# A change to a kernel

A Trainium2 kernel in raw Bass. Each change is traced through the code before it is run; then its result is given, and at the end why.

## The inputs

From the reference program:

~~~python
D_MODEL = 1024
BATCH = 1
SEQ = 1024
DEPTH = 2
RG_WIDTH = D_MODEL // 2
RG_BLOCKS = 8
RG_BLOCK = RG_WIDTH // RG_BLOCKS
CONV_WIDTH = 4
RG_C = 8.0
GLA_HEADS = 4
GLA_VDIM = D_MODEL // 2
GLA_KDIM = GLA_VDIM // 2
GLA_HK = GLA_KDIM // GLA_HEADS
GLA_HV = GLA_VDIM // GLA_HEADS
GLA_LOWRANK = 16
GLA_GATE_TAU = 16.0
GLA_CHUNK = 64
EVEN_IN = 2 * RG_WIDTH + 2 * GLA_KDIM + 2 * GLA_VDIM + GLA_LOWRANK
MIX_WIDTH = RG_WIDTH + GLA_VDIM
FOX_HEADS = 16
FOX_HD = D_MODEL // FOX_HEADS
FOX_BLOCK = 128
ODD_IN = 4 * D_MODEL + FOX_HEADS
D_FF = 4 * D_MODEL
N_EVEN = (DEPTH + 1) // 2
N_ODD = DEPTH // 2
ALPHA = (2 * DEPTH) ** 0.25
BETA = (8 * DEPTH) ** -0.25
LN_EPS = 1e-5
RMS_EPS = 1e-6
DEPTH_2 = 1
D_MIX = D_MODEL
D_A = D_MIX // 2
D_B = D_MIX - D_A
HEADS_A = 4
HEAD_DIM_A = D_A // HEADS_A
HEADS_B = 8
CHUNK = 128
CONV_B_WIDTH = 31
D_FF_2 = 2816
CONV_F_WIDTH = 3
D_IN = 2 * D_A + 2 * D_B
DEEPNORM_ALPHA = (2.0 * DEPTH_2) ** 0.25
_first_inputs = second_inputs
def setup_inputs(seed=0):
    out = dict(first_inputs(seed))
    for name, value in second_inputs(seed + 1).items():
        if name != "x":
            out[name + "_2"] = value
    return out
def setup_inputs(seed=0):
    import zlib
    import numpy as np
    out = dict(_drawn_inputs(seed))
    spreads = {}
    factors = {'ev_conv_b': 2.803,
     'ev_rg_ba': 44.453,
     'ev_rg_bx': 31.743,
     'ev_gla_w_up': 2.748,
     'ev_gla_b_up': 8.0,
     'ev_gla_norm_g': 6.141,
     'od_b_f': 32.28,
     'od_q_norm_g': 8.0,
     'od_k_norm_g': 8.0,
     'mlp_b1': 3.722,
     'mlp_b2': 2.675,
     'ln1_g_2': 2.69}
    for name, (base, spread) in spreads.items():
        noise = np.random.default_rng([zlib.crc32(name.encode()), seed]).standard_normal(out[name].shape)
        drawn = base * np.exp(spread * noise) if base else spread * noise
        out[name] = __import__('jax').numpy.asarray(drawn.astype(out[name].dtype))
    for name, factor in factors.items():
        out[name] = (out[name] * factor).astype(out[name].dtype)
    return out
~~~

## The kernel

This version passes the check below. Parts that the changes do not touch are left out, as marked.

~~~python
from contextlib import ExitStack, contextmanager
import numpy as np
import concourse.bass as bass
from concourse import mybir
F32 = mybir.dt.float32
F32R = mybir.dt.float32r
ALU = mybir.AluOpType
ACT = mybir.ActivationFunctionType
P = 128
D = 1024
SEQ = 1024
HALF = 512
# ... lines 13 to 27 left out
class Tally:
# ... lines 29 to 36 left out
    def wait_at(self, k):
# ... lines 38 to 41 left out
        elif self.per == 0:
# ... lines 43 to 84 left out
class Plan:
# ... lines 86 to 89 left out
        self.after = {}
        self.raw_last = {}
    def add(self, name, count, tiles, items, lead=0):
# ... lines 93 to 96 left out
        if items == 0:
            ph["first"] = []
            for j, (_, last, slot, _) in enumerate(tiles):
                before = last_by_slot.get(slot)
                if before is not None:
                    ph["first"].append(before)
                elif slot == 0:
                    ph["first"].append(("w_ready", self.tiles))
                else:
                    ph["first"].append(("gemm_done", self.slot_need.get(slot, 0)))
# ... lines 107 to 109 left out
            self.order.append(ph)
# ... lines 111 to 120 left out
        for j, (_, last, slot, _) in enumerate(tiles):
            before = self.slot_need.get(slot, 0) - self.items + lead
            if slot in last_by_slot:
                free.append(last_by_slot[slot] + 1)
                first.append(last_by_slot[slot] + 1)
            else:
                own = [t[1] for t in tiles if t[2] == slot][-1]
                free.append(own + 1 - items)
                first.append(before)
            last_by_slot[slot] = last
        for j in range(T):
            r = j % NRAW
            before = self.raw_last.get(r, -1) + 1 - self.tiles
            if j >= NRAW:
                raws.append(j - NRAW + 1)
            else:
                own = max(q for q in range(T) if q % NRAW == r)
                raws.append(max(before, own + 1 - T) if count > 1 else before)
        ph["free"], ph["first"], ph["raws"] = free, first, raws
        for slot, last in last_by_slot.items():
            self.slot_need[slot] = self.items + (count - 1) * items + last + 1
        self.items += count * items
        for j in range(T):
            self.raw_last[j % NRAW] = self.tiles + (count - 1) * T + j
        self.tiles += count * T
        self.phases[name] = ph
        self.order.append(ph)
    def claim(self, slots):
        for s in slots:
            self.slot_need[s + 1] = self.items
NSLOT, NRAW = 9, 2
RES_DVE = {1: 4, 2: 4, 3: 4, 4: 0, 5: 2}
RESID_STEPS = (1, 3, 5, 7)
FL_SLOT = 9
def res_dve(n):
    return sum(RES_DVE[i] for i in range(1, n + 1))
def res_pool(n):
    return NT + NT * n - res_dve(n)
def transposition_order():
    norm = lambda n: ([("u", n, 0, k) for k in range(NK)] + [("x", n, i) for i in range(4)] +
                      [("u", n, 1, k) for k in range(NK)])
    gate = lambda g: [("g", g, i) for i in range(2)]
    out = [("u", 0, h, k) for h in range(2) for k in range(NK)] + gate(0) + gate(1)
    out += norm(1) + norm(2) + gate(2) + gate(3) + norm(3) + norm(4)
    out += [("w", 0), ("s", 0)] + [(s, h, i) for h in range(2) for s in "cd" for i in range(4)] + norm(5)
    return out + [("x", 6, i) for i in range(4)]
BY_BLOCK = [[(4 * h + t, m) for t in range(4) for m in range(2)] for h in range(2)]
BY_COLUMN = [[(4 * h + t, m) for m in range(2) for t in range(4)] for h in range(2)]
ORDER0 = [0, 2, 1, 3]
AT0 = {u: i for i, u in enumerate([0, 1, 4, 5, 8, 9, 10, 11, 2, 3, 6, 7, 12, 13, 14, 15])}
# ... lines 171 to 178 stand in the diff
T_AT = {key: i for i, key in enumerate(transposition_order())}
# ... lines 180 to 186 stand in the diff
    T_BEFORE.append(([k for k, j in T_AT.items() if j < _i and T_BANK[j] == T_BANK[_i]] or [None])[-1])
def build(nc, A, out):
    ctx = ExitStack()
    with ctx:
        base = 16512
        end = nc.sbuf_usable_end
        def at(name, shape, offset, dt=F32):
            size = int(np.prod(shape[1:])) * 4
            assert offset + size <= end, (name, offset + size, end)
            return nc.alloc_sbuf_tensor_at(name, shape, dt, offset=offset)
        KB = 1024
        X = at("X", [P, NT, D], base)
        UH = at("UH", [P, NK, SEQ], base + 32 * KB, F32R)
        UL = at("UL", [P, NK, SEQ], base + 64 * KB, F32R)
        o = base + 96 * KB
        PV_W = 768
        names = {}
        def small(name, shape, dt=F32):
            nonlocal o
            t = at(name, shape, o, dt)
            names[name] = o
            o += (int(np.prod(shape[1:])) * 4 + 31) // 32 * 32
            return t
        PV = small("PV", [P, PV_W])
        VEC = small("VEC", [P, 29 * NK])
        MOD = small("MOD", [P, 4, 24])
        IDENT = small("IDENT", [P, P])
        ONES = small("ONES", [P, P])
        BLK = small("BLK", [P, P])
        MASKC = small("MASKC", [P, P])
        CS = small("CS", [P, NK])
        EPSL = small("EPSL", [P, 1])
        EPSR = small("EPSR", [P, 1])
        QKG = small("QKG", [P, 2])
# ... lines 221 to 232 left out
        WH.append(at("WHF", [P, P], scr[3] + 64 * KB, F32R))
        WL.append(at("WLF", [P, P], scr[3] + 64 * KB + 512, F32R))
        WR.append(at("WRF", [P, P], scr[3] + 64 * KB + 512))
# ... lines 236 to 238 left out
        def S(name):
            if name not in sems:
                sems[name] = ctx.enter_context(nc.semaphore(name))
            return sems[name]
# ... lines 243 to 271 left out
        def tile_t(w, k0, starts):
            w_ = 256 // len(starts)
            return lambda it, r: [(view3(r, 4)[:, :, i * w_:(i + 1) * w_],
                                   w.rearrange("(k p) m -> p k m", p=P)[:, k0:k0 + 4, bass.ds(s(it), w_)])
                                  for i, s in enumerate(starts)]
        ev_in, ev_out = A["ev_w_in"][0], A["ev_w_out"][0]
        od_in, od_out = A["od_w_in"][0], A["od_w_out"][0]
        def plan_even():
# ... lines 280 to 283 left out
            plan.add("rg_first", 1, [(xr(0), 2, 0), (yr(0), 3, 1)], 8)
            plan.add("rg", 3, [(xr(1), 2, 0), (yr(1), 3, 1), (wo(0), 19, 2, row)], 24)
            plan.add("rg_last", 1, [(wo(3), 15, 0, row)], 16)
            q0, k0, v0, g0, z0 = 2 * RG, 2 * RG + 256, 2 * RG + 512, 2 * RG + 1024, 2 * RG + 1536
            slot = 0
            for p in range(2):
                I = 0
                tiles = []
                def t(src, last, gate=None):
                    nonlocal slot
                    tiles.append((src, last, slot % 3, gate))
# ... lines 295 to 311 left out
                plan.add(f"gla{p}", 1, tiles, I + 20)
        def plan_mlp(l):
            w1, w2 = A["mlp_w1"][l], A["mlp_w2"][l]
            tiles = []
            for i in range(4):
                tiles.append((tile_m(w1, lambda it, i=i: it * 512 + i * P), 12 + i, i))
            for t in range(2):
                gate = lambda r, t=t: (view3(r, 2), GROW[:, t * 512:(t + 1) * 512].unsqueeze(1).broadcast_to([P, 2, 512]))
                for q in range(2):
                    tiles.append((lambda it, r, q=q, t=t: [(view3(r, 2), rows2(w2, it * 4 + q * 2, 2, t * 512, 512))],
                                  16 + 4 * t + 3, 4 + 2 * t + q, gate))
            plan.add(f"mlp{l}", D_FF // 512, tiles, 24)
        odd_tiles, odd_at = [], {}
        def plan_odd():
            vg = lambda p: [lambda it, p=p: p * P + 2 * D, lambda it, p=p: p * P + 3 * D]
            def tile(name, p, src, last, gate=None):
                odd_at[name, p] = len(odd_tiles)
                slot = FL_SLOT if name == "fl" else (len(odd_tiles) + 1) % 4
                odd_tiles.append((src, last, slot, gate))
# ... lines 331 to 350 left out
            plan.add("odd", 1, odd_tiles, 0)
        def plan_spatial():
            w_in, w_out = A["w_in_2"], A["w_out_2"]
            tiles = []
            def tile(src, last):
                tiles.append((src, SP_AT[last], len(tiles) % 4))
            def rows(k0, mh, last):
                for k in (k0, k0 + 2):
                    tile(lambda it, r, k=k: [(view3(r, 2), rows2(w_out, k, 2, mh * 512, 512))], last)
# ... lines 360 to 369 left out
            for mh in range(2):
                rows(4, mh, ("y", 0, mh, 3))
            for mh in range(2):
                rows(0, mh, ("x", 1, mh, 3))
            for mh in range(2):
                rows(4, mh, ("y", 1, mh, 3))
            plan.add("sp", 1, tiles, len(SP_ITEMS))
        def plan_ffn():
# ... lines 378 to 382 left out
            plan.add("ffn", D_FF2 // 256, tiles, 24, lead=8)
# ... lines 384 to 471 left out
        VR, NMR = (at(n, [P, 16], s0 + 64640 + 64 * i) for i, n in enumerate(("VR", "NMR")))
        LBR, LBN = (at(n, [P, 4], s0 + 64768 + 32 * i) for i, n in enumerate(("LBR", "LBN")))
        BSX = [at(f"BSX{i}", [P, P], a) for i, a in enumerate((names["BLK"], names["MASKA"], names["IDENTR"], s0 + 64832))]
# ... lines 475 to 483 left out
        def _(pe):
# ... lines 485 to 500 left out
            def three(out, parts, signal=None):
                for i, (wh, wl, xh, xl) in enumerate(parts):
# ... lines 503 to 540 left out
            def out_item(b, tb, mh, parts, signal=None):
                o = PS[:, b * HALF:(b + 1) * HALF]
                x = slice((tb % 4) * P, (tb % 4 + 1) * P)
                for i, (wh, wl, xh, xl) in enumerate(parts):
# ... lines 545 to 548 left out
            def out_rows(rows, halves=(0, 1)):
                for h in halves:
                    for tb, mh in BY_BLOCK[h]:
                        c = slice(mh * HALF, (mh + 1) * HALF)
                        out_item(d_bank(), tb, mh, [(t[0][:, c], t[1][:, c], xh[:, half(h)], xl[:, half(h)])
                                                    for t, xh, xl in rows])
            def t_bank(key):
# ... lines 556 to 559 left out
                elif before is not None:
                    pe.wait_ge(S("t_free"), T_AT[before] + 1)
                return bank(T_BANK[i])
# ... lines 563 to 584 left out
            def ada_columns(sums, col):
                ada_sum.take()
                for i, s in enumerate(sums):
# ... lines 588 to 601 left out
            def mlp(l):
# ... lines 603 to 609 left out
                def down(quad, h, first, take=0):
                    banks = [d_bank() for _ in quad]
                    for q in range(2):
# ... lines 613 to 616 left out
                        for b, (tb, mh) in zip(banks, quad):
                            x = slice((tb % 4) * P, (tb % 4 + 1) * P)
                            t = tiles[4 + 2 * mh + q]
# ... lines 620 to 678 left out
            def even():
# ... lines 680 to 682 left out
                def xr_yr(ph, fresh=None):
                    t = []
                    for h in range(2):
                        for m in range(2):
                            if h == 0:
                                t.append(w_tile(ph, m))
# ... lines 689 to 799 left out
            def odd(fresh):
# ... lines 801 to 857 left out
                def fill(p, n, part):
                    if p > 7:
                        return
                    if n < 8 and n != 8:
                        if part == 0:
                            qk_piece(p, 2 * (n // 2), lo if n % 2 == 0 else hi)
                        elif n in (2, 4, 6):
                            sum_piece(p, n - 1)
                    elif n == 8:
# ... lines 867 to 889 left out
                def turn_probs(n):
# ... lines 891 to 894 left out
                    for s in range(tb + 1):
# ... lines 896 to 901 left out
                        elif s == tb:
# ... lines 903 to 922 left out
                def out_unit(p, i, banks=(7,)):
                    h = i // 8
                    tb, mh = BY_BLOCK[h][i % 8]
                    t = odd_tile("o", p)
                    c = slice(mh * HALF, (mh + 1) * HALF)
                    pe.wait_ge(S("od_ml"), 2 * p + h + 1)
                    pe.wait_ge(S("od_b7f"), 18 * p + 9 * h + max(1, i % 8 + 2 - len(banks)))
                    out_item(banks[i % len(banks)], tb, mh, [(t[0][:, c], t[1][:, c], MOH, MOL)], S("od_b7"))
# ... lines 931 to 969 left out
                        fill(p + 1, n, 1)
                        values(N)
                        if unit is not None:
                            out_unit(p - 1, unit + 1)
                odd_tile("o", 7)
                t_gate(3)
                turn_out(7, 0)
                pe.wait_ge(S("t_free"), T_AT["g", 3, 1] + 1)
                for i in range(8):
                    out_unit(7, i, (7, 4, 5, 6))
                turn_out(7, 1)
                for i in range(8, 16):
                    out_unit(7, i, (7, 4, 5, 6))
                pe.wait_ge(S("od_b7f"), 144)
                w_ready.skip(len(odd_tiles))
                t_u(3, 0, *range(NK))
            def spatial(fresh):
                ph, turn_w, turn_d = PH["sp"], [0], [0]
                def tile():
                    turn_w[0] += 1
                    return w_tile(ph, turn_w[0] - 1)
                def sp_d_bank():
                    d_free.take()
                    d_free.wait_at(2)
                    turn_d[0] += 1
                    return NA + (turn_d[0] - 1) % 2
                def t_conv(h, *ts):
                    if h:
                        a_free.wait_at(NA)
                    pe.wait_ge(S("sp_cx"), 4 * (h + 1))
                    for t in ts:
                        b = t_bank(("c", h, t))
                        for c in range(4):
                            mm = pe.transpose(b[:, c * P:(c + 1) * P], CX[:, c, t * P:(t + 1) * P], IDENT[:, :])
# ... lines 1004 to 1009 stand in the diff
                            mm = pe.transpose(b[:, t * P:(t + 1) * P], YT[:, t, c * P:(c + 1) * P], IDENT[:, :])
                        mm.then_inc(S("t_done"), 1)
                def mix(h):
                    pe.wait_ge(S("va_n"), h + 1)
                    for c in range(4):
                        b = sp_d_bank()
                        for t in range(4):
                            mm = pe.matmul(PS[:, b * HALF + t * P:b * HALF + (t + 1) * P],
                                           VS[:, 4 * h + t, c * P:(c + 1) * P], WST[:, c, :],
                                           start=(t == 0), stop=(t == 3), skip_group_check=True)
                        mm.then_inc(done, 1)
                def row_item(x, h, t, w, mh):
                    o = bank(sp_d_bank())
                    k = slice((4 * h + t) * P, (4 * h + t + 1) * P)
                    for c in range(4):
                        wh, wl = (i[:, (c % 2) * HALF:(c % 2 + 1) * HALF] for i in w[c // 2])
                        pe.matmul(o, x[:, c, k], wh, start=(c == 0), stop=False)
                        pe.matmul(o, x[:, 4 + c, k], wh, start=False, stop=False)
                        mm = pe.matmul(o, x[:, c, k], wl, start=False, stop=(c == 3))
                    mm.then_inc(done, 1)
                def t_mix():
                    pe.wait_ge(S("sp_in"), 16)
                    b = t_bank(("w", 0))
                    for hh in range(4):
                        mm = pe.transpose(b[:, hh * P:(hh + 1) * P], WSR[:, hh, :], IDENT[:, :])
                    mm.then_inc(S("t_done"), 1)
                def t_sums():
                    pe.wait_ge(S("wst_ready"), 1)
                    b = t_bank(("s", 0))
                    pe.matmul(b, ONES[:, :], WST[:, :, :].rearrange("p a b -> p (a b)"), start=True, stop=True)\
                        .then_inc(S("t_done"), 1)
                ag = {}
                d_free.wait_at(ND)
                for c0 in (0, 2):
                    for h in range(2):
                        for c in (c0, c0 + 1):
                            for m in range(2):
                                if h == 0:
                                    ag[m, c] = tile()
                                u_item(ag[m, c], h, fresh=fresh if c == m == 0 else None, b=sp_d_bank() if m else None)
                                i = 2 * c + m
                                if h == 0 and i == 0:
                                    t_rows(4, 0, 1)
                                elif h == 0 and i == 1:
                                    t_rows(4, 2, 3)
                                    t_u(4, 1, 0, 1)
                                elif h == 0 and i == 2:
                                    t_u(4, 1, 2, 3)
                                elif h == 0 and i == 3:
                                    t_u(4, 1, 4, 5, 6, 7)
                                    t_mix()
                        if (c0, h) == (0, 1):
                            t_sums()
                for c in range(4):
                    u_item(tile(), 0)
                pe.wait_ge(S("brow_in"), 16)
                v = []
                for p in range(2):
                    v.append((tile(), tile()))
                    for t in range(4):
                        token_item(*v[p], t, extra=BROW[0:1, 256 * p:256 * p + 256])
                for p in range(2):
                    for t in range(4, 8):
# ... lines 1073 to 1080 stand in the diff
                        t_back(0, 2 * c, 2 * c + 1)
                mix(1)
                pe.wait_ge(S("ys_ready"), 4)
                for mh in range(2):
# ... lines 1085 to 1090 stand in the diff
                    if h:
                        pe.wait_ge(S("sm_ready"), 8)
                    for mh in range(2):
                        if h == 0:
# ... lines 1095 to 1102 stand in the diff
                    for t in range(4):
                        row_item(UL, 1, t, w, mh)
                        i = 4 * mh + t
                        if 3 <= i < 7:
                            t_u(5, 0, 2 * i - 6, 2 * i - 5)
            def ffn(fresh):
                ph = PH["ffn"]
                slots = [(WH[t[2]], WL[t[2]]) for t in ph["tiles"]]
                def up(h, m, fresh=None):
                    if h == 0:
                        w_ready.take()
                    u_item(slots[m], h, fresh=fresh)
                def down_half(h, order):
                    h_ready.take(2)
                    if order == BY_BLOCK[h] and h == 0:
                        w_ready.take(2)
                    for i, (tb, mh) in enumerate(order):
                        if h == 0 and i % 4 == 0 and order == BY_COLUMN[0]:
                            w_ready.take()
                        t = slots[4 + mh]
                        out_item(d_bank(), tb, mh, [(t[0][:, k * HALF:(k + 1) * HALF], t[1][:, k * HALF:(k + 1) * HALF],
                                                     FH[:, k, half(h)], FL[:, k, half(h)]) for k in range(2)])
                up(0, 0, fresh)
                t_rows(5, 0, 1)
                up(0, 1)
                t_rows(5, 2, 3)
                t_u(5, 1, 0, 1)
                up(0, 2)
                t_u(5, 1, 2, 3)
                up(0, 3)
                t_u(5, 1, 4, 5, 6, 7)
                d_free.wait_at(ND)
                with rounds(pe, ph["count"] - 1, (w_ready, 6), (a_free, 8), (d_free, 16), (h_ready, 4)) as it:
                    for m in range(4):
# ... lines 1137 to 1154 left out
        def _(act):
# ... lines 1156 to 1179 left out
            def t_take(key):
                act.wait_ge(S("t_done"), T_AT[key] + 1)
                return bank(T_BANK[T_AT[key]])
# ... lines 1183 to 1208 left out
            for i, n in enumerate(("od_q_norm_g", "od_k_norm_g")):
# ... lines 1210 to 1387 left out
            def odd():
# ... lines 1389 to 1402 left out
                def evict(p, u):
# ... lines 1404 to 1412 left out
                    elif u % 2 == 0:
# ... lines 1414 to 1492 left out
                for p in range(8):
                    for n in range(16):
# ... lines 1495 to 1502 left out
                        elif n >= 9:
# ... lines 1504 to 1507 left out
                        elif n == 8:
# ... lines 1509 to 1529 left out
            def spatial():
# ... lines 1531 to 1544 left out
                def v_gelu(p, *ts):
                    for t in ts:
                        b = sp_bank(("v", p, t))
                        free(act.activation(VS[:, t, 256 * p:256 * p + 256], b[:, 0:256], ACT.Gelu))
                def v_std(h):
                    act.wait_ge(S("va_var"), h + 1)
                    act.activation(VR[:, :], MV[:, :, 1], ACT.Sqrt, bias=EPSL[:, :]).then_inc(S("va_std"), 1)
# ... lines 1552 to 1557 left out
                def conv_out(c0, h):
                    act.wait_ge(S("sp_tap"), CONV_B * (c0 + 4 * h + 2))
                    for c in (c0, c0 + 1):
                        act.activation(CX[:, c, :], bank(4 + c), ACT.Copy).then_inc(S("sp_cx"), 1)
# ... lines 1562 to 1582 left out
                        g, bb = pv("ln_b_g_2", c), pv("ln_b_b_2", c)
                        act.activation(UL[:, c, half(h)], b, ACT.Silu, bias=bb, scale=g)
                        act.activation(VS[:, c, :], b, ACT.Silu, bias=bb, scale=g)\
                            .then_inc(S("t_free"), 1)
                def round_mix(h):
                    for c in range(4):
                        act.wait_ge(S("sp_ty"), 4 * h + c + 1)
                        act.activation(UH[:, c, half(h)], UU[:, c, :], ACT.Copy).then_inc(S("smh"), 1)
                gates(0, 0)
                t_rows(4, 0, 1, 2, 3)
                t_u(4, 1, 0, 1)
                gates(1, 0)
                t_u(4, 1, 2, 3, 4, 5, 6, 7)
                act.activation(WST[:, :, :], t_take(("w", 0)).rearrange("p (h t) -> p h t", h=4), ACT.Copy)\
                    .then_inc(S("t_free"), 1)
                gates(0, 1)
                gates(1, 1)
                act.activation(TY[:, :, :], t_take(("s", 0)).rearrange("p (h t) -> p h t", h=4), ACT.Copy)\
                    .then_inc(S("t_free"), 1)
                gates(2, 0)
                gates(3, 0)
                gates(2, 1)
                gates(3, 1)
                u_gelu(0, 0)
                u_gelu(1, 0)
                conv_out(0, 0)
                u_gelu(2, 0)
                u_gelu(3, 0)
                act.wait_ge(S("x_ready"), res_pool(4))
                v_gelu(0, 0, 1, 2, 3)
                v_gelu(1, 0, 1)
                conv_out(2, 0)
                v_gelu(1, 2, 3)
                v_gelu(0, 4)
# ... lines 1617 to 1642 stand in the diff
                silus(1, 0, 1, 2, 3)
                gd.skip(len(SP_ITEMS))
                block_stds(0)
                t_u(5, 0, *range(NK))
            def ffn():
                fc = Tally(act, S("conv_ready"))
                fp = Tally(act, S("prod_ready"))
                block_stds(1)
                def evict(g, h, between={}):
                    for m in range(4):
                        b = a_bank()
                        if m == 0:
                            h_done.take(2)
                        ch = lambda n, r: PV[:, bass.ds(g * 2 + (pcol[n] + 44 * r + (m if m < 2 else 20 + m)), 1)]
                        act.activation(FZ[:, m, 2:2 + HALF], b, ACT.Copy)
                        free(act.activation(FY[:, m, :], b, ACT.Identity, bias=ch("conv_f_b_2", 0),
                                            scale=ch("conv_f_w_2", 2)))
                        for f, *args in between.get(m, []):
                            f(*args)
                    for m in range(2):
                        fc.take()
                        act.activation(FY[:, m, :], FY[:, m, :], ACT.Silu).then_inc(S("silu"), 1)
                    fc.skip(2)
                    for m in range(2):
                        fp.take()
                        act.activation(FH[:, m, half(h)], FY[:, m, :], ACT.Copy).then_inc(S("fh"), 1)
                evict(0, 0, {0: [(t_rows, 5, 0, 1)], 1: [(t_rows, 5, 2, 3), (t_u, 5, 1, 0, 1)], 2: [(t_u, 5, 1, 2, 3)],
                             3: [(t_u, 5, 1, 4, 5, 6, 7)]})
                with rounds(act, D_FF2 // 256 - 1, (gd, 24), (mine, 8), (h_done, 4), (fc, 8), (fp, 4)) as it:
                    evict(it, 1)
                    gd.skip(8)
                    evict(it + 1, 0)
                    gd.skip(8)
                evict(D_FF2 // 256 - 1, 1)
# ... lines 1677 to 1689 left out
        def _(dve):
# ... lines 1691 to 1705 left out
            def ada_add(out, w, k, signal=None):
# ... lines 1707 to 1709 left out
                else:
                    ins = dve.scalar_tensor_tensor(out=out, in0=w, scalar=c, in1=out, op0=ALU.mult, op1=ALU.add)
# ... lines 1712 to 1715 left out
            def add_x(order, between=None):
                for i, (tb, mh) in enumerate(order):
                    b = d_bank()
                    x = X[:, tb, half(mh)]
                    free(dve.tensor_tensor(x, b, x, ALU.add))
# ... lines 1721 to 1740 left out
            def ul(n, h, *ks):
                for k in ks:
                    dve.wait_ge(S("t_free"), T_AT["u", n, h, k] + 1)
                    dve.tensor_tensor(UL[:, k, half(h)], bank(T_BANK[T_AT["u", n, h, k]]),
                                      UH[:, k, half(h)].bitcast(F32), ALU.subtract).then_inc(S(f"u_ready{h}"), 1)
            def resid(n, *tbs):
                dve.wait_ge(S("t_free"), T_AT["x", n, 3] + 1)
                for t in tbs:
# ... lines 1749 to 1751 left out
                    dve.tensor_tensor(x, x, XB[n][:, :], ALU.add).then_inc(S("x_res"), 1)
# ... lines 1753 to 1762 left out
            def ln_vectors(n, mod, alpha, bias=None, gate=None):
# ... lines 1764 to 1766 left out
                if mod is not None:
                    tt(ug, g, MOD[:, mod, 8:16], ALU.mult)
                    tt(ub, b, MOD[:, mod, 8:16], ALU.mult)
                    tt(ub, ub, MOD[:, mod, 0:8], ALU.add)
                ts(xg, g, alpha, None, ALU.mult)
                ts(xb, b, alpha, None, ALU.mult)
                if bias is not None:
# ... lines 1774 to 1776 left out
                    tt(xb, xb, bias, ALU.add)
            def modulation(l, src, a=0, b=24):
                ad = pv("ada_b", 24 * l + a, b - a)
                tt(MOD[:, l, a:b], src, ad, ALU.add)
                lo = max(a, 8)
                ts(MOD[:, l, lo:b], MOD[:, l, lo:b], 1.0, None, ALU.add)
            dve.sem_inc(S("d_free"), ND)
# ... lines 1784 to 1793 left out
            ts(u, le, 1.0, None, ALU.add)
# ... lines 1795 to 1798 left out
            tt(ll, ll, c, ALU.add)
# ... lines 1800 to 1816 left out
            def even():
                rga = Tally(dve, S("rg_a"))
                cch = Chain(dve, S("conv_chain"))
                def conv_and_gates(c):
                    pc = lambda n, j=0: PV[:, bass.ds(c + (pcol[n] + j), 1)]
                    for h in range(2):
                        af.take()
                        xc = XC[:, half(h)]
                        cch.done(dve.tensor_scalar(xc, XR[:, 3 + h * HALF:3 + h * HALF + HALF],
                                                   pc("ev_conv_w", 12), pc("ev_conv_b"), ALU.mult, ALU.add))
                        for k in range(2, -1, -1):
                            ins = dve.scalar_tensor_tensor(out=xc, in0=XR[:, k + h * HALF:k + h * HALF + HALF],
                                                           scalar=pc("ev_conv_w", 4 * k), in1=xc,
                                                           op0=ALU.mult, op1=ALU.add)
# ... lines 1831 to 1835 left out
                def lru():
                    rga.take()
                    cch.done(dve.tensor_tensor(HS[:, :], AA[:, :], AA[:, :], ALU.mult))
                    dve.scalar_tensor_tensor(out=TH[:, :], in0=HS[:, :], scalar=1.0, in1=TH[:, :],
                                             op0=ALU.add, op1=ALU.mult).then_inc(S("lru"), 1)
# ... lines 1841 to 1844 left out
                    cch.done(dve.tensor_tensor_scan(HS[:, :], AA[:, :], GI[:, :], 0.0, ALU.mult, ALU.add))
# ... lines 1846 to 1880 left out
                for p in range(2):
# ... lines 1882 to 1889 left out
                    for h in range(2):
                        chain.done(dve.tensor_tensor_scan(B[1][:, half(h)], CHM[:, :], B[0][:, half(h)], 0.0,
                                                          ALU.mult, ALU.add))
# ... lines 1893 to 1909 left out
                    for q in range(4):
                        banks = (d_bank(), d_bank())
                        for i in range(4):
                            n = 4 * q + i
                            if n == 15:
                                dve.sem_inc(S("d_free"), 1)
                                mine.skip()
                                break
                            for hh in range(2):
                                r = slice(64 * hh, 64 * hh + 64)
                                ins = dve.scalar_tensor_tensor(
                                    out=STT_[r, n + 1, :], in0=STT_[r, n, :], scalar=DEC[r, n:n + 1],
                                    in1=banks[i % 2][r, (i // 2) * 256 + hh * P:(i // 2) * 256 + (hh + 1) * P],
                                    op0=ALU.mult, op1=ALU.add)
# ... lines 1924 to 2027 left out
            def odd():
# ... lines 2029 to 2041 left out
                def remainder(p, e):
# ... lines 2043 to 2045 left out
                    for i, (tl, t, th) in enumerate(((QL, QT, QH), (KL, KT, KH))):
# ... lines 2047 to 2049 left out
                def scores(N):
# ... lines 2051 to 2059 left out
                    dve.tensor_tensor_reduce(out=PR[N % 2][:, 0:w], in0=PS[:, 0:w],
                                             in1=NF[hh][:, 0:w], scale=1.0, scalar=-3.0e38, op0=ALU.add,
# ... lines 2062 to 2088 left out
                def out_unit(p, i, banks=(7,)):
                    h = i // 8
                    tb, mh = BY_BLOCK[h][i % 8]
# ... lines 2092 to 2094 left out
                    x = X[:, tb, half(mh)]
                    dve.tensor_tensor(x, bank(banks[i % len(banks)]), x, ALU.add).then_inc(S("od_b7f"), 1)
# ... lines 2097 to 2146 left out
            def spatial():
# ... lines 2148 to 2152 left out
                def product(c, h):
                    af.wait_at(SP_A["b", c, h] + 1)
                    y = YB[c][:, CONV_PAD + h * HALF:CONV_PAD + (h + 1) * HALF]
                    free(dve.scalar_tensor_tensor(out=y, in0=sp_bank(("a", c, h)), scalar=pv("b_in_2", 8 + c), in1=y,
                                                  op0=ALU.add, op1=ALU.mult))
                def conv(c0, h, between):
                    mine.wait_at(0)
                    for i in range(2 * CONV_B):
                        for f, *args in between.get(i, []):
                            f(*args)
                        if i >= 2:
                            dve.wait_ge(S("sp_tap"), taps[0] - 1)
                        elif h:
                            dve.wait_ge(S("sp_cx"), c0 + i + 1)
                        elif c0 and i == 0:
                            dve.wait_ge(S("t_free"), T_AT["s", 0] + 1)
                            dve.wait_ge(S("u_ready1"), NK * 5)
                        c, k = c0 + i % 2, CONV_PAD - i // 2
                        x = YB[c][:, k + h * HALF:k + (h + 1) * HALF]
                        w, y = pv("conv_b_w_2", 4 * k + c), bank(4 + c)
                        if i < 2:
                            ins = dve.tensor_scalar(y, x, w, pv("conv_b_b_2", c), ALU.mult, ALU.add)
                        else:
                            ins = dve.scalar_tensor_tensor(out=y, in0=x, scalar=w, in1=y, op0=ALU.mult, op1=ALU.add)
                        ins.then_inc(S("sp_tap"), 1)
                        taps[0] += 1
                def mask():
# ... lines 2180 to 2182 left out
                def mix_bias():
# ... lines 2184 to 2186 left out
                    for c in range(4):
                        ins = dve.scalar_tensor_tensor(out=BSX[c][:, :], in0=TY[:, c, :], scalar=vec("ab", 4)[:, c:c + 1],
                                                       in1=BSX[c][:, :], op0=ALU.mult, op1=ALU.add)
                    chain.done(ins)
                def v_stats(h, p):
# ... lines 2192 to 2206 left out
                def v_inverse(h):
                    inverse(VR[:, :], NMR[:, :], MV[:, :, 0], "va", h)
                def conv_inverse(h):
                    inverse(LBR[:, :], LBN[:, :], MVB[:, :, 0], "lb", h)
                def conv_stats(h):
                    for t in range(4):
# ... lines 2213 to 2217 left out
                        ins = dve.bn_stats(BSTB[:, t, :], bank(T_BANK[T_AT[key]]) if h else YT[:, t, :])
                    chain.done(ins)
                    for t in range(4):
                        ins = dve.bn_aggr(MVB[:, t, :], BSTB[:, t, :])
                    ins.then_inc(S("lb_var"), 1)
                def mixed(h, *cs):
                    for c in cs:
                        b = sp_bank(("m", c, h))
                        af.wait_at(SP_A["u", c, h] + 1)
                        if 4 * h + c:
                            dve.wait_ge(S("sp_ty"), 4 * h + c)
                        free(dve.scalar_tensor_tensor(out=TY[:, :, :], in0=b.rearrange("p (c t) -> p c t", c=4),
                                                      scalar=vec("ag", 4)[:, c:c + 1],
                                                      in1=BSX[c][:, :].unsqueeze(1).broadcast_to([P, 4, P]),
                                                      op0=ALU.mult, op1=ALU.add))
                        mine.wait_at(0)
                        dve.tensor_tensor(UU[:, c, :], UU[:, c, :], TY[:, :, :].rearrange("p a b -> p (a b)"), ALU.mult)\
                            .then_inc(S("sp_ty"), 1)
                def mix_low(h):
                    for c in range(4):
                        dve.wait_ge(S("smh"), 4 * h + c + 1)
                        dve.tensor_tensor(UH[:, 4 + c, half(h)], UU[:, c, :], UH[:, c, half(h)].bitcast(F32),
                                          ALU.subtract).then_inc(S("sm_ready"), 1)
                def silu_low(h, *cs):
                    for c in cs:
                        dve.wait_ge(S("t_free"), T_AT["d", h, c] + 1)
                        dve.tensor_tensor(UL[:, 4 + c, half(h)], VS[:, c, :], UL[:, c, half(h)].bitcast(F32),
                                          ALU.subtract).then_inc(S("ys_ready"), 1)
                def add(s, h, i):
                    mh, t = i // 4, i % 4
                    x = X[:, 4 * h + t, half(mh)]
                    free(dve.tensor_tensor(x, sp_bank((s, h, mh, t)), x, ALU.add))
                xhat(1)
                for c in range(4):
                    ins = dve.memset(YB[c][:, 0:CONV_PAD], 0.0)
                chain.done(ins)
                product(0, 0)
# ... lines 2255 to 2276 stand in the diff
                    if 4 <= i:
                        ul(5, 0, 2 * i - 8, 2 * i - 7)
                gd.skip(len(SP_ITEMS))
                af.skip(len(SP_A))
                stats(4, 5, 6, 7)
            def ffn():
                for m in range(4):
                    ins = dve.memset(FZ[:, m, 0:2], 0.0)
                chain.done(ins)
                silu, fh = Tally(dve, S("silu")), Tally(dve, S("fh"))
                fch = Chain(dve, S("ffn_chain"))
                conv = Tally(dve, S("conv_ready"))
                def gate_half(g, h, between={}):
                    gd.skip(4)
                    for m in range(4):
                        af.take()
                        w = lambda r: PV[:, bass.ds(g * 2 + (pcol["conv_f_w_2"] + 44 * r + (m if m < 2 else 20 + m)), 1)]
                        y = FY[:, m, :]
                        fch.done(dve.scalar_tensor_tensor(out=y, in0=FZ[:, m, 1:1 + HALF], scalar=w(1), in1=y,
                                                          op0=ALU.mult, op1=ALU.add))
                        dve.scalar_tensor_tensor(out=y, in0=FZ[:, m, 0:HALF], scalar=w(0), in1=y,
                                                 op0=ALU.mult, op1=ALU.add).then_inc(S("conv_ready"), 1)
                        conv.take()
                        if h == 0:
                            fch.done(dve.tensor_copy(FZ[:, m, 0:2], FZ[:, m, HALF:HALF + 2]))
                        else:
                            fch.done(dve.memset(FZ[:, m, 0:2], 0.0))
                        ul(5, 1, *between.get(m, []))
                def gate_tail(h, i):
                    m = i % 2
                    if i < 2:
                        silu.take()
                        dve.tensor_tensor(FY[:, m, :], FY[:, m, :], FY[:, 2 + m, :], ALU.mult)\
                            .then_inc(S("prod_ready"), 1)
# ... lines 2311 to 2314 left out
                def final(t):
# ... lines 2316 to 2320 left out
                    dve.scalar_tensor_tensor(out=x, in0=x, scalar=RS[:, t:t + 1], in1=XB[6][:, :],
                                             op0=ALU.mult, op1=ALU.add).then_inc(S("y_ready"), 1)
# ... lines 2323 to 2328 left out
                with rounds(dve, D_FF2 // 256 - 1, (gd, 24), (conv, 8), (mine, 16), (af, 8), (silu, 4), (fh, 4),
# ... lines 2330 to 2353 left out
        def _(sp):
# ... lines 2355 to 2369 left out
            for ph in plan.order:
# ... lines 2371 to 2380 left out
                def load(it):
                    for j, (src, _, _, _) in enumerate(ph["tiles"]):
# ... lines 2383 to 2386 left out
                        elif v > 0:
# ... lines 2388 to 2402 left out
        def _(pool):
# ... lines 2404 to 2421 left out
            def resid(n, first=None, count=NT):
                pool.wait_ge(S("t_free"), T_AT["x", n, 3] + 1)
                first = RES_DVE[n] if first is None else first
                for t in range(first, min(first + count, NT)):
# ... lines 2426 to 2429 left out
                    pool.tensor_tensor(x, x, XB[n][:, :], ALU.add).then_inc(S("x_ready"), 1)
# ... lines 2431 to 2434 left out
            for ph in plan.order:
                T = len(ph["tiles"])
                def split(it):
                    for j, (src, _, slot, gate) in enumerate(ph["tiles"]):
# ... lines 2439 to 2442 left out
                        if ph["items"]:
# ... lines 2444 to 2452 left out
                            elif v > 0:
# ... lines 2454 to 2474 left out
                if ph["count"] > 1:
                    per = [16 * sum(len(t[0](0, RAW[0])) for j, t in enumerate(ph["tiles"]) if j % NRAW == i)
# ... lines 2477 to 2479 left out
                    if n_gated:
                        pairs.append((gated, n_gated))
# ... lines 2482 to 2506 left out
~~~

## The check

Each version is built for the chip and then run in the instruction-level simulator with its race detector on. The run must end, and the outputs must be finite and agree with the reference within bounds. A version can fail by a data race, a semaphore race, a deadlock, NaN or inf, wrong values, a read of memory that it has not written, or a refusal by the build. The simulator fills memory that was never written with NaN and refuses most reads of bytes that still belong to an earlier tile.

## Change 1, to the kernel above

~~~diff
--- before.py
+++ after.py
@@ -171,8 +171,7 @@
 BANK0 = [5, 5, 6, 6, 5, 6, 5, 6, 5, 5, 6, 6, 5, 6, 5, 6]
 SP_ITEMS = ([(m, c, h) for c0 in (0, 2) for h in range(2) for c in (c0, c0 + 1) for m in "ba"] +
             [("u", c, 0) for c in range(4)] + [("v", p, t) for p in range(2) for t in range(4)] +
-            [("v", 0, t) for t in range(4, 8)] + [("v", 1, 4), ("v", 1, 5)] + [("m", c, 0) for c in range(4)] +
-            [("v", 1, t) for t in range(6, 8)] + [("u", c, 1) for c in range(4)] + [("m", c, 1) for c in range(4)] +
+            [("v", p, t) for p in range(2) for t in range(4, 8)] + [("m", c, 0) for c in range(4)] + [("u", c, 1) for c in range(4)] + [("m", c, 1) for c in range(4)] +
             [(s, h, mh, t) for s, h in (("y", 0), ("x", 0), ("x", 1), ("y", 1)) for mh in range(2) for t in range(4)])
 SP_AT = {key: i for i, key in enumerate(SP_ITEMS)}
 SP_A = {key: i for i, key in enumerate([k for k in SP_ITEMS if k[0] in "buv"])}
@@ -180,7 +179,9 @@
 T_BANK, T_BEFORE = [], []
 for _i, _key in enumerate(transposition_order()):
     _low = _key[:2] in (("x", 2), ("g", 2)) or _key[:3] == ("u", 2, 1)
-    if _key[:2] in (("c", 1), ("d", 1)):
+    if _key[:2] == ("d", 0):
+        T_BANK.append(4 + _key[2] % 2)
+    elif _key[:2] in (("c", 1), ("d", 1)):
         T_BANK.append(((0, 1, 4, 5) if _key[0] == "c" else (6, 7, 0, 1))[_key[2]])
     else:
         T_BANK.append((2 if _low else 5 if _key[:2] == ("g", 3) else 6) + _i % 2)
@@ -1004,6 +1005,7 @@
                         mm.then_inc(S("t_done"), 1)
                 def t_back(h, *cs):
                     pe.wait_ge(S("lb_n"), h + 1)
+                    pe.wait_ge(S("sp_cx"), 6 + 2 * h)
                     for c in cs:
                         b = t_bank(("d", h, c))
                         for t in range(4):
@@ -1073,8 +1075,7 @@
                         token_item(*v[p], t, extra=BROW[0:1, 256 * p:256 * p + 256])
                         if p == 0 and t < 6:
                             t_conv(0, 2 * t - 8, 2 * t - 7)
-                        if (p, t) == (1, 5):
-                            mix(0)
+                mix(0)
                 for c in range(4):
                     u_item(tile(), 1)
                     if c < 2:
@@ -1085,6 +1086,7 @@
                     w = tile(), tile()
                     for t in range(4):
                         row_item(UL, 0, t, w, mh)
+                t_conv(1, 0, 1, 2, 3)
                 pe.wait_ge(S("sm_ready"), 4)
                 w = []
                 for h in range(2):
@@ -1095,8 +1097,8 @@
                             w.append((tile(), tile()))
                         for t in range(4):
                             row_item(UH, h, t, w[mh], mh)
-                t_conv(1, 0, 1, 2, 3)
-                t_back(1, 0, 1, 2, 3)
+                        if (h, mh) == (1, 0):
+                            t_back(1, 0, 1, 2, 3)
                 pe.wait_ge(S("ys_ready"), 8)
                 for mh in range(2):
                     w = tile(), tile()
@@ -1617,26 +1619,26 @@
                 conv_rows(0, 1)
                 v_gelu(0, 5)
                 conv_rows(2, 3)
+                v_gelu(0, 6)
                 v_std(0)
-                v_gelu(0, 6, 7)
+                v_gelu(0, 7)
                 v_apply(0)
                 v_gelu(1, 4)
                 conv_std(0)
                 v_gelu(1, 5)
                 conv_apply(0)
-                v_gelu(1, 6)
+                conv_out(0, 1)
+                v_gelu(1, 6, 7)
                 round_mix(0)
-                v_gelu(1, 7)
                 u_gelu(0, 1)
                 silus(0, 0, 1)
-                v_std(1)
                 u_gelu(1, 1)
                 silus(0, 2, 3)
+                v_std(1)
                 v_apply(1)
                 u_gelu(2, 1)
                 u_gelu(3, 1)
                 round_mix(1)
-                conv_out(0, 1)
                 conv_out(2, 1)
                 conv_std(1)
                 conv_apply(1)
@@ -2255,22 +2257,32 @@
                 ul(4, 1, 0, 1, 2, 3)
                 product(1, 0)
                 ul(4, 1, 4, 5, 6, 7)
-                conv(0, 0, {4: [(mask,)], 12: [(product, 0, 1)], 26: [(product, 1, 1)], 40: [(product, 2, 0)],
-                            54: [(product, 3, 0)], 58: [(mix_bias,)]})
-                conv(2, 0, {6: [(product, 2, 1)], 20: [(product, 3, 1)]})
-                conv(0, 1, {2: [(v_stats, 0, 0)], 14: [(v_stats, 0, 1)], 20: [(v_inverse, 0)], 24: [(conv_stats, 0)],
-                            28: [(conv_inverse, 0)], 34: [(mixed, 0, 0, 1, 2, 3)], 38: [(mix_low, 0)],
-                            44: [(v_stats, 1, 0), (v_stats, 1, 1)], 48: [(v_inverse, 1)], 52: [(silu_low, 0, 0, 1)],
-                            58: [(silu_low, 0, 2, 3)]})
+                conv(0, 0, {4: [(mask,)], 17: [(product, 0, 1)], 34: [(product, 1, 1)], 51: [(product, 2, 0)],
+                            56: [(mix_bias,)]})
+                product(3, 0)
+                conv(2, 0, {10: [(product, 2, 1)], 26: [(product, 3, 1)]})
+                conv(0, 1, {14: [(v_stats, 0, 0)], 34: [(v_stats, 0, 1)], 44: [(conv_stats, 0)], 48: [(v_inverse, 0)]})
                 x_ready(4, 0)
                 x_ready(4, 1)
-                adds = [("y", 0, i) for i in range(8)] + [("x", 0, i) for i in range(8)] + [("x", 1, i) for i in range(8)]
-                steps = {8 + 2 * i: [(add, *a)] for i, a in enumerate(adds)}
-                conv(2, 1, {0: [(mixed, 1, 0, 1, 2, 3)], 4: [(mix_low, 1)], **steps})
+                conv(2, 1, {2: [(conv_inverse, 0)], 14: [(mixed, 0, 0, 1, 2, 3)], 18: [(mix_low, 0)],
+                            26: [(v_stats, 1, 0), (v_stats, 1, 1)], 34: [(silu_low, 0, 0, 1)], 44: [(silu_low, 0, 2, 3)],
+                            48: [(v_inverse, 1)], 56: [(mixed, 1, 0, 1, 2, 3)], 60: [(mix_low, 1)]})
+                for i in range(8):
+                    add("y", 0, i)
                 conv_stats(1)
+                for i in range(4):
+                    add("x", 0, i)
+                conv_inverse(1)
+                for i in range(4, 8):
+                    add("x", 0, i)
                 stats(0, 1, 2, 3)
-                conv_inverse(1)
-                silu_low(1, 0, 1, 2, 3)
+                for i in range(4):
+                    add("x", 1, i)
+                silu_low(1, 0, 1)
+                add("x", 1, 4)
+                silu_low(1, 2, 3)
+                for i in range(5, 8):
+                    add("x", 1, i)
                 xhat(0)
                 for i in range(8):
                     add("y", 1, i)
~~~

### Trace

1. The hunks in order.
 - `SP_ITEMS`: v(1,6) and v(1,7) move ahead of the four m(·,0).
 - `T_BANK`: ("d",0,c) goes to bank 4 + c%2, so banks 4, 5, 4, 5.
 - PE `t_back`: adds a wait on `sp_cx` ≥ 6 + 2h.
 - PE: `mix(0)` moves after all v items; `t_conv(1)` moves before the x rows; `t_back(1)` moves after x(1, mh 0).
 - ACT: `conv_out(0,1)` moves ahead of v_gelu(1,6,7); `v_gelu(0,6)`, `round_mix(0)` and `v_std(1)` shift.
 - DVE: products, statistics, mixed and silu_low move between tap positions; the y0, x0 and x1 adds leave `conv(2,1)`.

2. Does PE issue match `SP_ITEMS`? PE now issues v(0,4..7), v(1,4..7), mix(0), u(·,1), mix(1), y0, x0, x1, y1, which is the new list. The "buv" subsequence in `SP_A` is unchanged. ACT consumes v(0,4), (0,5), (0,6), (0,7), (1,4), (1,5), (1,6), (1,7), then u(0..3,1). DVE consumes a(0,0), (1,0), (0,1), (1,1), (2,0), (3,0), (2,1), (3,1), then m0, m1, y0, x0, x1, y1. Every counter sees its own order.

3. Early DVE part: can moving `product(3,0)` behind `conv(0,0)` lock? a(2,0) and a(3,0) hold the two D banks. a(2,1) needs product(2,0), at tap 51, and a(3,1) needs product(3,0). ACT `u_gelu(0,0)` waits for PE past a(3,1), but product(3,0) needs only 62 taps and its gate. `conv(2,0)` does not wait for `conv_out(0,0)`. `conv(0,1)` waits `sp_cx` 1 and 2, supplied after u_gelu(1,0). No cycle.

4. Are the products complete before the taps that read them? `conv` begins with `mine.wait_at(0)`. Products (2,0) and (3,0) precede `conv(2,0)`; (2,1) and (3,1) lie inside it and precede `conv(2,1)`; (0,1) and (1,1) precede `conv(0,1)`. A product of half 1 starts at column CONV_PAD + 512, where the last half-0 tap read ends. `mix_bias` at tap 56 reads the sums in TY; the sums' matmul follows b/a(1,1), whose products' banks were freed by (0,0) and (1,0).

5. Banks 4 and 5 are the sharpest question: can PE write d(0,0) while `conv(0,1)` accumulates there? `sp_cx` grows by two per `conv_out`: 2, 4, then 6 after conv_out(0,1). That call waits `CONV_B * (c0 + 4 * h + 2)` = 31·6 = 186 taps, exactly 62·3. So ≥ 6 means both banks were completed and copied. d(0,2) returns to bank 4 and waits through `T_BEFORE` for `t_free` of d(0,0), incremented by the second Silu. c(1,2) and c(1,3) then follow d(0,2) and d(0,3) in banks 4 and 5 by the same wait.

6. Banks 6 and 7: `conv(2,1)` overwrites them after the c(0,·) transposes used them. Its first waits, `sp_cx` ≥ 3 and 4, alone do not cover the readers. `conv_stats(0)`, at tap 44 of `conv(0,1)`, reads `YT[:, t, :]`, which the ACT copies out of those banks produce. The lines holding its wait are left out, but its input is ACT's result, so the read has to follow. d(1,0) and d(1,1) later enter 6 and 7 only after `sp_cx` ≥ 8, meaning conv_out(2,1) finished.

7. Is CX overwritten early? conv_out(0,1) rewrites CX rows 0 and 1, which PE read for c(0,·). On ACT it follows both `conv_rows` calls and conv_apply(0), so all four c(0) transposes had completed.

8. Deadlock across the middle. ACT v_std(0) needs v_stats(0,1), tap 34; v_apply(0) needs v_inverse(0), tap 48; conv_std(0) needs tap 44. conv_apply(0) needs conv_inverse(0), at tap 2 of `conv(2,1)`, which depends on conv_out(2,0) only. conv_out(0,1) then needs 186 taps, already met. PE reaches mix(0) after v(1,7), which needs v(1,5) freed, and that comes before conv_apply(0).

9. Continuing: mixed(0), tap 14, needs mix(0). round_mix(0) needs mixed(0), and mix_low(0), tap 18, needs round_mix(0). v_stats(1,·), tap 26, needs v_gelu(1,7), earlier on ACT. silu_low(0), taps 34 and 44, needs the silus; PE issues t_back(0,0,1) after u(0,1) and t_back(0,2,3) after u(1,1), alternating with ACT's u_gelu and silus. v_std(1) and v_inverse(1), tap 48, then v_apply(1) feed mix(1). mixed(1) at 56 and mix_low(1) at 60 need u_gelu and round_mix(1), both before conv_out(2,1). All 248 taps finish without any y0 add, so the moved adds block nothing.

10. Tail. PE runs y0, then t_conv(1), gated by `a_free` and `sp_cx` 8, then x0, x(1,0), t_back(1). DVE runs y0 adds, conv_stats(1), x0 0..3, conv_inverse(1), x0 4..7, x1 0..3, silu_low(1,0,1), x1 4. t_back(1) needs lb_n 2, hence conv_inverse(1); PE reaches it needing only frees of x1 0 and 1, before silu_low(1). d(1,2) and d(1,3) in banks 0 and 1 wait for c(1,0) and c(1,1). Closed.

11. Shared buffers. silus(0) writes VS tiles 0..3, which mix(0) reads; PE issues d(0) after mix(0), and the Trainium skill says matmuls complete in program order, so `t_done` covers it. mix(1) reads tiles 4..7. round_mix(0), mix_low(0) and silus(0) write half 0 of UH and UL, whose readers precede mix(0); half 1 is rewritten only after mix(1). UU for half 1 is written by `u_gelu`, whose body is left out; its need for mix_low(0) fits the order in step 9. conv_apply(1) rewrites YT after silus(0) saw the d(0) transposes done.

12. Does `stats(0,1,2,3)` read X too early, now directly after the x0 adds? The Vector page of the Trainium skill warns that the drain does not make a same-engine read-after-write safe. The body of `stats` is left out; `stats(4,5,6,7)` also follows its y1 adds with only `ul` between, and `ul` waits on `t_free`, not on the adds. That points to a wait inside, though it cannot be shown. y0→x0 adds on one tile are eight items apart, ordered through `done` and the two-bank `d_free` wait.

13. No fault was found. The riskiest new access is PE's d(0) write into banks 4 and 5, closed by `pe.wait_ge(S("sp_cx"), 6 + 2 * h)`; the remaining doubt is an unseen wait such as that in `stats`. The forecast is that the version passes.

Verdict before the run: it passes the check (chance of passing: 77 in 100).

### Result

The version passed the check. It also gave the right result on a Trainium2 chip.

## Why change 1 passed

A near version failed with a data race:

~~~text
RaceCondition: Single-core race (core 0)
READ(YB3_193) without proper synchronization with prior op WRITE(YB3_193) which is DVE instruction #2110, but this READ is only synchronized with DVE instructions through #2107.
[cut]
~~~

From that version to this one:

~~~diff
--- before.py
+++ after.py
@@ -180,5 +180,7 @@
 for _i, _key in enumerate(transposition_order()):
     _low = _key[:2] in (("x", 2), ("g", 2)) or _key[:3] == ("u", 2, 1)
-    if _key[:2] in (("c", 1), ("d", 1)):
+    if _key[:2] == ("d", 0):
+        T_BANK.append(4 + _key[2] % 2)
+    elif _key[:2] in (("c", 1), ("d", 1)):
         T_BANK.append(((0, 1, 4, 5) if _key[0] == "c" else (6, 7, 0, 1))[_key[2]])
     else:
@@ -1004,4 +1006,5 @@
                 def t_back(h, *cs):
                     pe.wait_ge(S("lb_n"), h + 1)
+                    pe.wait_ge(S("sp_cx"), 6 + 2 * h)
                     for c in cs:
                         b = t_bank(("d", h, c))
@@ -1625,4 +1628,5 @@
                 v_gelu(1, 5)
                 conv_apply(0)
+                conv_out(0, 1)
                 v_gelu(1, 6, 7)
                 round_mix(0)
@@ -1636,5 +1640,4 @@
                 u_gelu(3, 1)
                 round_mix(1)
-                conv_out(0, 1)
                 conv_out(2, 1)
                 conv_std(1)
@@ -2257,5 +2260,6 @@
                 conv(0, 0, {4: [(mask,)], 17: [(product, 0, 1)], 34: [(product, 1, 1)], 51: [(product, 2, 0)],
                             56: [(mix_bias,)]})
-                conv(2, 0, {0: [(product, 3, 0)], 10: [(product, 2, 1)], 26: [(product, 3, 1)]})
+                product(3, 0)
+                conv(2, 0, {10: [(product, 2, 1)], 26: [(product, 3, 1)]})
                 conv(0, 1, {14: [(v_stats, 0, 0)], 34: [(v_stats, 0, 1)], 44: [(conv_stats, 0)], 48: [(v_inverse, 0)]})
                 x_ready(4, 0)
~~~

The tightest place is the first read of YB[3] in `conv(2, 0, ...)`. `product(3, 0)` writes that buffer's half 0. In `conv`, the tap at i = 1 uses `c, k = c0 + i % 2, CONV_PAD - i // 2`, so c = 3. No wait is printed for that tap: the `sp_tap` wait needs i >= 2, the `sp_cx` wait needs h = 1, and the `t_free`/`u_ready1` waits need i = 0. The write is therefore covered only by `mine.wait_at(0)`, the first line of `conv`, and only for products issued before the call.

This version issues `product(3, 0)` ahead of `conv(2, 0, ...)`, so that line covers it. The near version had `0: [(product, 3, 0)]`, which runs after the wait. Its message reports a READ of YB3 ordered only through DVE #2107, while the WRITE is #2110. The numbers fit that product and the i = 1 tap: the last `sp_tap` wait, at tap 61 of `conv(0, 0, ...)`, covers taps through 59, so taps 60 and 61 and then the product are the next three instructions, #2108 to #2110. Both are Vector instructions. The rule that queue order alone does not make a same-engine read-after-write safe comes from the Trainium skill's Vector engine page, and the message enforces it.

`product(2, 1)` and `product(3, 1)` stay inside `conv(2, 0, ...)` safely: they write from CONV_PAD + HALF, where half-0 reads end. The starting kernel had `product(3, 0)` at tap 54 of `conv(0, 0, ...)`, also before the wait.

The trace in hindsight. The forecast was right. Step 4 decided it: `mine.wait_at(0)` opens `conv`, and products (2,0) and (3,0) precede `conv(2,0)`. The closing step instead ranked the d(0) bank write as riskiest.

Step 8 is false in "depends on conv_out(2,0) only": `conv(2, 1, ...)` also opens with `mine.wait_at(0)`, behind two `x_ready` calls. Step 10 is false in "needing only frees of x1 0 and 1": `pe.wait_ge(S("sm_ready"), 8)` comes before the x(1, mh 0) items too.

Steps 6, 11 and 12 rested partly on left-out lines: the `conv_stats` wait, the `u_gelu` body and the `stats` body. Step 8's v(1,7) claim rests on a bank count not printed. The pass settles these for the simulator's checks, and the chip run gave the right result.

To carry over. When a producer moves into or out of a callback list inside a loop, check whether the routine's opening wait still comes after it, and whether the first reads before the loop's own waits touch what it writes.
